# A change to a kernel

A Trainium2 kernel in raw Bass. Each change is traced through the code before it is run; then its result is given, and at the end why.

## The inputs

From the reference program:

~~~python
D_MODEL = 1024
BATCH = 1
SEQ = 256
DEPTH = 1
HEAD_DIM = D_MODEL // 8
DN_HEADS = 4
DN_DK = HEAD_DIM
DN_DV = HEAD_DIM
DN_CONV = 4
DN_CHUNK = 64
FOX_HEADS = 4
FOX_HD = HEAD_DIM
FOX_BLOCK = 128
MOE_EXPERTS = 32
MOE_TOPK = 4
MOE_FF = D_MODEL
MOE_BLOCK = 128
SWIGLU_LIMIT = 7.0
SWIGLU_ALPHA = 1.702
N_MOD = 6
RMS_EPS = 1e-6
L2_EPS = 1e-6
DN_QKV = DN_HEADS * (2 * DN_DK + DN_DV)
DN_W = DN_HEADS * DN_DV
FOX_W = FOX_HEADS * FOX_HD
IN_SIZES = (DN_QKV, DN_W, DN_HEADS, DN_HEADS, 3 * FOX_W, FOX_HEADS, D_MODEL, D_MODEL)
N_IN = sum(IN_SIZES)
kernel_name = "hybrid_deltanet_fox_moe_adaln"
_drawn_inputs = setup_inputs
def setup_inputs(seed: int = 0) -> dict:
    key = jax.random.key(seed)
    ks = jax.random.split(key, 24)
    f32 = jnp.float32
    nrm = jax.random.normal
    x = nrm(ks[0], (BATCH, SEQ, D_MODEL), f32)
    c = nrm(ks[1], (BATCH, D_MODEL), f32)
    w_ada = nrm(ks[2], (DEPTH, D_MODEL, N_MOD * D_MODEL), f32) * (0.5 * D_MODEL ** -0.5)
    b_ada = 0.02 * nrm(ks[3], (DEPTH, N_MOD * D_MODEL), f32)
    g_norm1 = 1.0 + 0.02 * nrm(ks[4], (DEPTH, D_MODEL), f32)
    w_in = nrm(ks[5], (DEPTH, D_MODEL, N_IN), f32) * D_MODEL ** -0.5
    conv_w = nrm(ks[6], (DEPTH, DN_CONV, DN_QKV), f32) * DN_CONV ** -0.5
    a_log = jnp.log(jax.random.uniform(ks[7], (DEPTH, DN_HEADS), f32, 1.0, 16.0))
    dt = jnp.exp(jax.random.uniform(ks[8], (DEPTH, DN_HEADS), f32, math.log(1e-3), math.log(1e-1)))
    dt_bias = jnp.log(jnp.expm1(dt))
    g_onorm = 1.0 + 0.02 * nrm(ks[9], (DEPTH, DN_DV), f32)
    b_fgate = jax.random.uniform(ks[10], (DEPTH, FOX_HEADS), f32, 1.0, 4.0)
    w_o_delta = nrm(ks[11], (DEPTH, DN_W, D_MODEL), f32) * DN_W ** -0.5
    w_o_fox = nrm(ks[12], (DEPTH, FOX_W, D_MODEL), f32) * FOX_W ** -0.5
    w_out = nrm(ks[13], (DEPTH, D_MODEL, D_MODEL), f32) * D_MODEL ** -0.5
    g_norm2 = 1.0 + 0.02 * nrm(ks[14], (DEPTH, D_MODEL), f32)
    w_router = nrm(ks[15], (DEPTH, D_MODEL, MOE_EXPERTS), f32) * D_MODEL ** -0.5
    b_router = 0.01 * nrm(ks[16], (DEPTH, MOE_EXPERTS), f32)
    w_gate_up = nrm(ks[17], (DEPTH, MOE_EXPERTS, D_MODEL, 2 * MOE_FF), f32) * D_MODEL ** -0.5
    b_gate_up = 0.01 * nrm(ks[18], (DEPTH, MOE_EXPERTS, 2 * MOE_FF), f32)
    w_down = nrm(ks[19], (DEPTH, MOE_EXPERTS, MOE_FF, D_MODEL), f32) * MOE_FF ** -0.5
    b_down = 0.01 * nrm(ks[20], (DEPTH, MOE_EXPERTS, D_MODEL), f32)
    g_final = 1.0 + 0.02 * nrm(ks[21], (D_MODEL,), f32)
    return {"x": x, "c": c, "w_ada": w_ada, "b_ada": b_ada, "g_norm1": g_norm1, "w_in": w_in,
            "conv_w": conv_w, "a_log": a_log, "dt_bias": dt_bias, "g_onorm": g_onorm, "b_fgate": b_fgate,
            "w_o_delta": w_o_delta, "w_o_fox": w_o_fox, "w_out": w_out, "g_norm2": g_norm2,
            "w_router": w_router, "b_router": b_router, "w_gate_up": w_gate_up, "b_gate_up": b_gate_up,
            "w_down": w_down, "b_down": b_down, "g_final": g_final}
def setup_inputs(seed=0):
    import zlib
    import numpy as np
    out = dict(_drawn_inputs(seed))
    spreads = {}
    factors = {'g_norm1': 2.874,
     'g_onorm': 4.882,
     'b_gate_up': 55.644,
     'b_down': 64.0,
     'g_final': 7.412,
     'g_norm2': 6.842,
     'b_router': 7.585}
    for name, (base, spread) in spreads.items():
        noise = np.random.default_rng([zlib.crc32(name.encode()), seed]).standard_normal(out[name].shape)
        drawn = base * np.exp(spread * noise) if base else spread * noise
        out[name] = __import__('jax').numpy.asarray(drawn.astype(out[name].dtype))
    for name, factor in factors.items():
        out[name] = (out[name] * factor).astype(out[name].dtype)
    return out
~~~

## The kernel

This version passes the check below. Parts that the changes do not touch are left out, as marked.

~~~python
from contextlib import ExitStack
import concourse.bass as bass
from concourse import mybir
F32 = mybir.dt.float32
U32 = mybir.dt.uint32
F32R = mybir.dt.float32r
ALU = mybir.AluOpType
ACT = mybir.ActivationFunctionType
AX = mybir.AxisListType
P = 128
BIG = 1e30
def mask_columns():
    kept = [("ident", P), ("iota_slot", 64), ("iota_expert", 32), ("rms_eps", 1), ("ones", P), ("before", P),
            ("bias_row", 64), ("fold", 32)]
    early = [("cum_chunk", P), ("suffix_chunk", P), ("cum_all_ones", 2 * P),
             ("outside_strict", P), ("outside_incl_t", P), ("fox_open", P), ("fox_outside", P)]
# ... lines 17 to 19 left out
        at, d = 0, {}
# ... lines 21 to 25 left out
def layer_kernel(nc, x, c, w_ada, b_ada, g_norm1, w_in, conv_w, a_log, dt_bias, g_onorm, b_fgate,
                 w_o_delta, w_o_fox, w_out, g_norm2, w_router, b_router, w_gate_up, b_gate_up,
                 w_down, b_down, g_final, kept_masks, early_masks, out):
    T, D = x.shape[1], x.shape[2]
    KD = D // P
    TT = T // P
    HD = g_onorm.shape[1]
    H = a_log.shape[1]
    CH = 64
    NCH = T // CH
    E = w_router.shape[2]
# ... lines 37 to 44 left out
    UNIT = 2048
    NSTREAM = 8
    LEVELS = 6
# ... lines 48 to 54 left out
    (KEPT, NKEPT), (EARLY, NEARLY) = mask_columns()
    with ExitStack() as ctx:
# ... lines 57 to 59 left out
        kept_at = -(-nc.sbuf_base // 32) * 32
# ... lines 61 to 65 left out
        ps = ctx.enter_context(nc.psum_tensor("ps", [P, 8, 512], F32))
        def rounded(name, at, n):
            return nc.alloc_sbuf_tensor_at(name, [P, n], F32R, offset=at)[:, :]
        sems = {}
        def S(name):
            if name not in sems:
                sems[name] = ctx.enter_context(nc.semaphore(name))
            return sems[name]
        flat = ring[:, :, :].rearrange("p u n -> p (u n)")
        def arena(at, n):
            return flat[:, NSTREAM * UNIT + at:NSTREAM * UNIT + at + n]
        def keep(at, n):
            return kept[:, at:at + n]
# ... lines 79 to 85 stand in the diff
        up_a = keep(7680, 512)
        sig_a = act_t = keep(8192, 512)
# ... lines 88 to 94 left out
        mod = keep(o + 128, 48)
# ... lines 96 to 101 left out
        xg = keep(o + 2793, 1024).rearrange("p (k c) -> p k c", k=KD)
        assert o + 2793 + 1024 <= PERSIST
# ... lines 104 to 115 stand in the diff
        mod_rows = keep(8704, 512)
        small_t = keep(9216, 256)
# ... lines 118 to 144 stand in the diff
        w_t = dec_a
        state = Lm[:, 0]
# ... lines 147 to 154 stand in the diff
        def em(name, w=None):
# ... lines 156 to 163 left out
        s12 = sm(24).rearrange("p (t c) -> p t c", t=TT)
        alog_b, dt_b, fg_b = sm(4), sm(4), sm(4)
        beta = sm(8).rearrange("p (t h) -> p t h", t=TT)
        y8, ab8, e8, u8, l8, g8 = [sm(16).rearrange("p (t h) -> p t h", t=TT) for _ in range(6)]
        ea = sm(4)
        cums = sm(48).rearrange("p (a t h) -> p a t h", a=3, t=TT)
        bx = sm(8).rearrange("p (t h) -> p t h", t=TT)
        kdf = sm(8).rearrange("p (t h) -> p t h", t=TT)
        eg = sm(16).rearrange("p (h n) -> p h n", h=H)
# ... lines 173 to 198 left out
        def vec(name, i=0, n=1):
            return vecs[:, BCVEC[name] + i:BCVEC[name] + i + n]
# ... lines 201 to 207 left out
        def wait_past_first(eng, sem, count):
            if not (isinstance(count, int) and count == 0):
                eng.wait_ge(sem, count)
        def bank(b, a=0, n=512):
            return ps[:, b, a:a + n]
        win3 = w_in[0].rearrange("(k p) n -> p k n", p=P)
        def ada_unit(part, k):
# ... lines 215 to 222 stand in the diff
            return [(name, u, win_unit(col + 256 * u)) for u in us]
        UNITS = ada_part(0) + win_part("dn", 0, range(6))
        UNITS += ada_part(1, (0, 1)) + win_part("fqk", COL_FOX, (0, 1, 2)) + ada_part(1, (2, 3, 4))
        UNITS += win_part("fqk", COL_FOX, (3,)) + ada_part(1, (5,)) + win_part("fv", COL_FOX + 2 * W, (0, 1))
# ... lines 227 to 236 stand in the diff
        SUMMED_NAMES = [f"ada{part}" for part in SUMMED]
        USED_AT = {}
# ... lines 239 to 243 left out
        WHOLE = 1
# ... lines 245 to 256 stand in the diff
        def unit_r(n):
            return lo_slots[n % NSTREAM]
        def unit_arrived(pe, name, i):
            n = UNIT_AT[(name, i)]
            pe.wait_ge(S(f"slot_in{n % NSTREAM}"), 16 * (n // NSTREAM + 1))
            return unit_sb(n)
# ... lines 263 to 267 left out
        def _(sp):
# ... lines 269 to 300 left out
            def load_gu(e, par, v, k0=0, kk=4, refill=False):
                s0 = par * KD + 4 * v + k0
                sp.dma_start(flat[:, s0 * UNIT:(s0 + kk) * UNIT].rearrange("p (k n) -> p k n", k=kk),
                             gu_rows(e, v)[:, k0:k0 + kk, :]).then_inc(
                    expert_chunk_sem(s0 if kk == 2 and not refill else par * KD + 4 * v), 16)
            def dn_rows(e, j):
                return w_down[0, e, j * 4 * P:(j + 1) * 4 * P, :].rearrange("(p k) n -> p (k n)", k=4)
            def load_dn(e, par, j):
                if j == 1:
                    sp.dma_start(flat[:, 18 * UNIT:20 * UNIT], dn_rows(e, 1)).then_inc(S("dn_high_in"), 16)
                elif par == 0:
# ... lines 312 to 329 stand in the diff
            sp.wait_ge(S("ya_ps"), 4)
            load_gu(0, 0, 0, 0, 2)
            load_gu(1, 1, 1, 0, 2)
            sp.wait_ge(S("merged_ready"), 4)
            load_gu(1, 1, 0, 0, 2)
            sp.wait_ge(S("out_ps"), 2)
# ... lines 336 to 341 stand in the diff
            def next_gu(I, i, par, vs=range(2)):
# ... lines 343 to 416 left out
        def _(pe):
            def mm(dst, lhsT, rhs, start, stop):
                return pe.matmul(dst, lhsT, rhs, start=start, stop=stop, skip_group_check=True)
# ... lines 420 to 519 left out
            def project(name, u, ms=(0, 1)):
                n = nproj[0]
                b = n % 2
                if (name, u) in SPLIT:
                    last = project_split(name, u, ms)
                    if ms[-1] == 1:
                        last.then_inc(S("unit_used"), 1)
# ... lines 527 to 531 left out
                for m in ms:
# ... lines 533 to 539 stand in the diff
                    nproj[0] += 1
# ... lines 541 to 551 left out
            last.then_inc(S("small_ps"), 1)
# ... lines 553 to 566 stand in the diff
            last.then_inc(S("cums_ps"), 1)
# ... lines 568 to 587 left out
            for t in range(TT):
                for h in range(H):
# ... lines 590 to 596 stand in the diff
            last.then_inc(S("tok_ps"), 1)
# ... lines 598 to 662 left out
            last.then_inc(S("fox_ps"), 1)
# ... lines 664 to 684 stand in the diff
                            2: lambda: fox_branch(0), 3: lambda: ada_over_rows(2, 6)}
            for n in range(NCH):
# ... lines 687 to 705 left out
                elif n % 2:
                    cols = rows if n == 1 else slice(0, P)
# ... lines 708 to 711 left out
                if n == 2:
                    pe.wait_ge(S("obT_ready"), 1)
                between_vnew[n]()
            pe.wait_ge(S("yb_taken"), 1)
# ... lines 716 to 735 stand in the diff
# ... lines 736 to 743 left out
            def raw_logits(half):
# ... lines 745 to 747 left out
                if half == 1:
# ... lines 749 to 762 stand in the diff
# ... lines 763 to 769 left out
            pe.wait_ge(S("gt2b_ready"), 1)
# ... lines 771 to 927 left out
        def _(act):
# ... lines 929 to 948 left out
            link(A(rstd, bank(5, 0, T), ACT.Ln, scale=1.0 / D, bias=km("rms_eps")))
# ... lines 950 to 960 stand in the diff
                    else:
                        act.wait_ge(S("unit_used"), USED_AT[SPLIT[prev]])
                A(hi_buf_r(n)[:, :, cols], w[:, :, cols], ACT.Copy).then_inc(S("split_hi"), 1)
# ... lines 964 to 976 left out
            def take(name, u):
                n = nproj[0]
                nproj[0] += 1
                ahead = n - WHOLE + 2
                if 2 <= ahead < BEFORE_GATES:
                    split_hi(ahead, 0)
                    split_hi(ahead, 1)
                if name == "dn":
                    return
                act.wait_ge(S("unit_used"), USED_AT[(name, u)])
                src = bank(n % 2).rearrange("p (m n) -> p m n", m=2)
                f = {"z": ACT.Silu, "gates": ACT.Sigmoid}.get(name, ACT.Copy)
                if name == "fv":
                    dst = fv[:, :, 256 * u:256 * u + 256]
                else:
                    dst = {"fqk": fqk, "z": zT, "gates": gates}[name][:, 2 * u:2 * u + 2, :]
                A(dst, src, f).then_inc(S("proj_taken"), 1)
# ... lines 994 to 999 left out
            A(small_t[0:12, :], ps[0:12, 2, 0:T], ACT.Copy).then_inc(S("small_t_ready"), 1)
# ... lines 1001 to 1017 stand in the diff
                    S("qk_sq_ready"), 1)
# ... lines 1019 to 1025 stand in the diff
                last = A(tmp[:, i * 512:(i + 1) * 512], bank(b), ACT.Ln, bias=km("rms_eps"))
            last.then_inc(S("qk_ss_taken"), 1)
            act.wait_ge(S("qk_ss_taken"), 1)
            for half in range(2):
                dst = tmp[:, half * 1024:(half + 1) * 1024]
                A(dst, dst, ACT.Exp, scale=-0.5).then_inc(S("qk_rstd"), 1)
            take("fv", 0)
# ... lines 1033 to 1042 stand in the diff
                split_hi(n, 0)
                split_hi(n, 1)
            take("gates", 0)
            for s in range(1, LEVELS):
# ... lines 1047 to 1054 stand in the diff
                        for h in range(H):
# ... lines 1056 to 1058 left out
                if s == 4:
                    act.wait_ge(S("fox_ps"), 3)
                    A(fox_pt0[:, 0:2, :], ps[:, 2, :].rearrange("p (h n) -> p h n", h=2), ACT.Copy)
                    A(fox_pt0[:, 2:4, :], ps[:, 7, :].rearrange("p (h n) -> p h n", h=2), ACT.Copy).then_inc(
                        S("fox_pt_ready"), 1)
                if s == 5:
# ... lines 1065 to 1086 stand in the diff
                    last = A(u_sb[:, t, h, :], bank(3 + t, h * P, P), ACT.Square,
                             accum_out=oss[:, t, h:h + 1])
# ... lines 1089 to 1095 stand in the diff
                dst = h2tok[:, t, 512 * b:512 * b + 512].rearrange("s (k p) -> s p k", k=4)
                return A(dst, runs_of(bank(2 * t + b)), ACT.Copy)
            for b in range(2):
# ... lines 1099 to 1101 left out
                for t in range(TT):
# ... lines 1103 to 1119 stand in the diff
            for t in range(TT):
# ... lines 1121 to 1173 left out
        def _(dve):
# ... lines 1175 to 1249 left out
            add_rows(1, 3)
# ... lines 1251 to 1278 stand in the diff
            dve.wait_ge(S("cums_taken"), 1)
# ... lines 1280 to 1290 left out
            for half in range(2):
# ... lines 1292 to 1294 left out
                if half == 0:
                    STT(v, v, SCALE, r, ALU.mult, ALU.mult).then_inc(S("unit_qk"), 1)
                else:
                    TTn(v, v, r, ALU.mult).then_inc(S("unit_qk"), 1)
            dve.wait_ge(S("unit_qk"), 2)
            dve.wait_ge(S("cums_ps"), 2)
            for t in range(TT):
                for h in range(H):
                    row = bank(3 + h // 2, (h % 2) * T + t * P, P)
                    STT(dec_l[:, t, h, :], row, cums[:, 0, t, h:h + 1], em("outside_strict"), ALU.subtract, ALU.add)
# ... lines 1305 to 1313 stand in the diff
                           ALU.mult)
# ... lines 1315 to 1320 left out
            for t in range(TT):
                last = per_head(vb[:, t], 3 + t, beta[:, t, :])
# ... lines 1323 to 1329 stand in the diff
                               ALU.mult, ALU.mult)
# ... lines 1331 to 1395 left out
            for n in range(NCH):
                t, r = n // 2, (n % 2) * CH
                rows = slice(r, r + CH)
                if n > 0:
                    dve.wait_ge(S("ws_ps"), n)
                    TTn(vnew[rows, t], u_sb[rows, t], ps[rows, 2, :].rearrange("p (h n) -> p h n", h=H),
                        ALU.subtract).then_inc(S("vnew_ready"), 1)
                if n < 2:
                    add_rows(2, 4 + 2 * n)
                if n < NCH - 1:
# ... lines 1406 to 1408 left out
                    else:
                        for h in range(H):
# ... lines 1411 to 1416 stand in the diff
                        take_yb(0)
# ... lines 1418 to 1427 left out
            link(STT(A2, mod[:, 32:40], 1.0, vec("g2", 0, KD), ALU.add, ALU.mult))
# ... lines 1429 to 1453 stand in the diff
                dve.wait_ge(S("out_ps"), g + 1)
                for m in (2 * g, 2 * g + 1):
                    STT(xT[:, m, :], bank((5, 6, 7, 4)[g], (m % 2) * T, T), mod[:, 16 + m:17 + m],
                        xT[:, m, :], ALU.mult, ALU.add).then_inc(S("x1_ready"), 1)
                if g == 2:
                    dve.wait_ge(S("ss_half"), 1)
                    TS(x1_eps, x1_ss[:, :, 0], 1.0 / D, EPS, ALU.mult, ALU.add).then_inc(S("x1_eps_ready"), 1)
# ... lines 1461 to 1593 left out
            def normed(t, d):
                cols = slice(512 * d, 512 * d + 512)
# ... lines 1596 to 1601 left out
                normed(0, t)
# ... lines 1603 to 1618 stand in the diff
            for half in range(2):
                hi, lo = slice(64 * half, 64 * half + E), slice(64 * half + E, 64 * half + 2 * E)
# ... lines 1621 to 1626 stand in the diff
# ... lines 1627 to 1634 left out
    same = (r // 64) == (q // 64)
# ... lines 1636 to 1649 left out
        for name, (at, w) in d.items():
# ... lines 1651 to 1671 left out
~~~

## The check

Each version is built for the chip and then run in the instruction-level simulator with its race detector on. The run must end, and the outputs must be finite and agree with the reference within bounds. A version can fail by a data race, a semaphore race, a deadlock, NaN or inf, wrong values, a read of memory that it has not written, or a refusal by the build. The simulator fills memory that was never written with NaN and refuses most reads of bytes that still belong to an earlier tile. The race detector takes semaphore waits and drains, with what follows from them, as order. Queue order serves between TensorE's matmuls and transposes, except in the row-tile case below; on another engine it does not order a compute instruction's write after an earlier compute instruction's read, whatever the distance. It also counts as data races, when nothing orders them, two engines on one PSUM bank and 32-partition quadrant, reads included; two matmuls from different row tiles of one tiling mode into one bank and quadrant; and two Pool instructions in which different Q7 cores both read or both write the same 16 partitions, the cores being counted from each operand's start partition. A wait on an engine's compute instruction covers its earlier compute instructions. Most reads of SBUF or PSUM bytes last written under another tensor's name are refused, padding included.

## Change 1, to the kernel above

~~~diff
--- before.py
+++ after.py
@@ -79,7 +79,7 @@
         def arena_r(name, at, n):
             return rounded(name, ring_at + 4 * (NSTREAM * UNIT + at), n)
         h2tok = keep(0, 2048).rearrange("p (t d) -> p t d", t=TT)
-        bias_raw = keep(2048, 1024).rearrange("p (b n) -> p b n", b=2)
+        bias_raw = keep(0, 1024).rearrange("p (b n) -> p b n", b=2)
         dn_kept = keep(2048, 2 * UNIT)
         ypair = keep(6144, 1024)
         gate_a = keep(7168, 512)
@@ -104,12 +104,12 @@
         act_t_last = keep(o + 2281, 512)
         xtok = keep(0, 2048).rearrange("p (t d) -> p t d", t=TT)
         xT = keep(6144, 2048).rearrange("p (k n) -> p k n", k=KD)
-        hT = keep(4096, 2048).rearrange("p (k n) -> p k n", k=KD)
         hT_hi_r = rounded("hT_hi", kept_at + 4 * 4096, 2048).rearrange("p (k n) -> p k n", k=KD)
         hT_lo_r = rounded("hT_lo", kept_at + 4 * 2048, 2048).rearrange("p (k n) -> p k n", k=KD)
         hT_first = keep(0, 2048).rearrange("p (k n) -> p k n", k=KD)
-        bias_hi_r = rounded("bias_hi", kept_at + 4 * 3072, 1024).rearrange("p (b n) -> p b n", b=2)
-        merged = keep(4096, 2048).rearrange("p (k n) -> p k n", k=KD)
+        bias_hi_r = rounded("bias_hi", kept_at + 4 * 1024, 1024).rearrange("p (b n) -> p b n", b=2)
+        merged_hi_r = rounded("merged_hi", kept_at + 4 * 4096, 2048).rearrange("p (k n) -> p k n", k=KD)
+        merged_lo_r = rounded("merged_lo", kept_at, 2048).rearrange("p (k n) -> p k n", k=KD)
         gt2b = keep(2048, 1024).rearrange("p (k n) -> p k n", k=KD)
         x1sq = keep(3072, 1024).rearrange("p (t n) -> p t n", t=TT)
         run_rows = keep(o + 2793, 512)
@@ -118,27 +118,27 @@
         fox_e0 = keep(0, 512).rearrange("p (h n) -> p h n", h=H)
         fox_e1 = keep(512, 1024).rearrange("p (h n) -> p h n", h=H)
         fox_p0 = keep(1536, 512).rearrange("p (h n) -> p h n", h=H)
-        fox_p1 = arena(10276, 1024).rearrange("p (h n) -> p h n", h=H)
+        fox_p1 = arena(10240, 1024).rearrange("p (h n) -> p h n", h=H)
         fox_pt0 = keep(0, 1024).rearrange("p (h n) -> p h n", h=H)
         fox_pt1 = keep(1024, 512).rearrange("p (h n) -> p h n", h=H)
         gates = arena(0, 4096).rearrange("p (m n) -> p m n", n=T)
         zT = arena(4096, 1024).rearrange("p (m n) -> p m n", n=T)
-        qkv = arena(8228, 3072).rearrange("p (m n) -> p m n", n=T)
+        qkv = arena(8192, 3072).rearrange("p (m n) -> p m n", n=T)
         qn, kn, vT = qkv[:, 0:4, :], qkv[:, 4:8, :], qkv[:, 8:12, :]
-        fqk = arena(11300, 2048).rearrange("p (m n) -> p m n", n=T)
-        fv = arena(13348, 1024).rearrange("p (t n) -> p t n", t=TT)
-        masks_early = arena(14372, NEARLY)
-        gb = arena(16292, 2048).rearrange("p (t h n) -> p t h n", t=TT, h=2 * H)
-        kbx = arena(18340, 1024).rearrange("p (t h n) -> p t h n", t=TT, h=H)
-        vb = arena(19364, 1024).rearrange("p (t h n) -> p t h n", t=TT, h=H)
+        fqk = arena(11264, 2048).rearrange("p (m n) -> p m n", n=T)
+        fv = arena(13312, 1024).rearrange("p (t n) -> p t n", t=TT)
+        masks_early = arena(14336, NEARLY)
+        gb = arena(16384, 2048).rearrange("p (t h n) -> p t h n", t=TT, h=2 * H)
+        kbx = arena(18432, 1024).rearrange("p (t h n) -> p t h n", t=TT, h=H)
+        vb = arena(19456, 1024).rearrange("p (t h n) -> p t h n", t=TT, h=H)
         kd = arena(20480, 1024).rearrange("p (t h n) -> p t h n", t=TT, h=H)
         attn_t = arena(21504, 1024).rearrange("p (t h n) -> p t h n", t=TT, h=H)
         tmp = arena(22528, 2048)
         Lm = arena(5120, 1024).rearrange("p (t h n) -> p t h n", t=TT, h=H)
         Mm = arena(6144, 1024).rearrange("p (t h n) -> p t h n", t=TT, h=H)
         Rm = arena(7168, 1024).rearrange("p (t h n) -> p t h n", t=TT, h=H)
-        Xm = arena(16292, 1024).rearrange("p (t h n) -> p t h n", t=TT, h=H)
-        Um = arena(17316, 1024).rearrange("p (t h n) -> p t h n", t=TT, h=H)
+        Xm = arena(16384, 1024).rearrange("p (t h n) -> p t h n", t=TT, h=H)
+        Um = arena(17408, 1024).rearrange("p (t h n) -> p t h n", t=TT, h=H)
         dec_l = arena(22528, 1024).rearrange("p (t h n) -> p t h n", t=TT, h=H)
         dec_a = arena(23552, 1024).rearrange("p (t h n) -> p t h n", t=TT, h=H)
         u_sb = dec_l
@@ -147,8 +147,10 @@
         vnew = Mm
         o_sb = Rm
         exg = keep(o + 1257, 1024).rearrange("p (h n) -> p h n", h=H)
-        oaT = arena(11264, 1024).rearrange("p (h n) -> p h n", h=H)
-        obT = arena(10240, 1024).rearrange("p (h n) -> p h n", h=H)
+        oaT_hi_r = arena_r("oaT_hi", 9216, 1024).rearrange("p (h n) -> p h n", h=H)
+        oaT_lo_r = arena_r("oaT_lo", 8192, 1024).rearrange("p (h n) -> p h n", h=H)
+        obT_hi_r = arena_r("obT_hi", 10240, 1024).rearrange("p (h n) -> p h n", h=H)
+        obT_lo_r = arena_r("obT_lo", 11264, 1024).rearrange("p (h n) -> p h n", h=H)
         def km(name):
             a, w = KEPT[name]
             return masks_kept[:, a:a + w]
@@ -215,8 +217,9 @@
             return w_ada[0, k * P:(k + 1) * P, part * UNIT:(part + 1) * UNIT], None
         def win_unit(col):
             return win3[:, :, col:col + 256], ("p (k n) -> p k n", dict(k=KD))
-        def rows_unit(w, r0, kk):
-            return (w[0, r0:r0 + kk * P, :].rearrange("(k p) n -> p k n", p=P), ("p (k n) -> p k n", dict(k=kk)))
+        def columns_unit(w, col, n):
+            kk = UNIT // n
+            return (w[0].rearrange("(k p) n -> p k n", p=P)[:, :, col:col + n], ("p (k n) -> p k n", dict(k=kk)))
         def ada_part(part, ks=range(KD)):
             return [(f"ada{part}", k, ada_unit(part, k)) for k in ks]
         def win_part(name, col, us):
@@ -227,10 +230,9 @@
         UNITS += ada_part(1, (6, 7)) + win_part("z", COL_Z, (0, 1))
         UNITS += win_part("gates", COL_GATES, range(5)) + ada_part(2, range(3))
         UNITS += win_part("gates", COL_GATES, range(5, 8)) + ada_part(2, range(3, KD))
-        UNITS += [("wo_fox", u, rows_unit(w_o_fox, 256 * u, 2)) for u in range(2)]
-        UNITS += [("wo_delta", u, rows_unit(w_o_delta, 256 * u, 2)) for u in range(2)]
-        wout3 = w_out[0].rearrange("(k p) n -> p k n", p=P)
-        UNITS += [("w_out", u, (wout3[:, :, 256 * u:256 * u + 256], ("p (k n) -> p k n", dict(k=KD)))) for u in range(4)]
+        UNITS += [("wo_fox", u, columns_unit(w_o_fox, 512 * u, 512)) for u in range(2)]
+        UNITS += [("wo_delta", u, columns_unit(w_o_delta, 512 * u, 512)) for u in range(2)]
+        UNITS += [("w_out", u, columns_unit(w_out, 256 * u, 256)) for u in range(4)]
         NUNITS = len(UNITS)
         UNIT_AT = {(name, i): n for n, (name, i, _) in enumerate(UNITS)}
         SUMMED = (1, 2)
@@ -245,12 +247,21 @@
         SPLIT = [("dn", u) for u in range(WHOLE, 6)] + [("fqk", u) for u in range(4)]
         SPLIT += [("fv", u) for u in range(2)] + [("z", u) for u in range(2)]
         BEFORE_GATES = len(SPLIT)
-        SPLIT += [("gates", u) for u in range(6)]
-        HI_BUF = [n % 2 for n in range(BEFORE_GATES)] + [0, 1, 1, 1, 2, 2]
+        SPLIT += [("gates", u) for u in range(8)]
+        AFTER_GATES = len(SPLIT)
+        SPLIT += [("wo_fox", u) for u in range(2)] + [("wo_delta", u) for u in range(2)]
+        SPLIT += [("w_out", u) for u in range(4)]
+        SPLIT_AT = {unit: n for n, unit in enumerate(SPLIT)}
+        HI_BUF = [n % 2 for n in range(BEFORE_GATES)] + [0, 1, 1, 1, 2, 2, 3, 4] + [3, 4] * 4
         HI_PREV = [max([j for j in range(n) if HI_BUF[j] == b], default=None) for n, b in enumerate(HI_BUF)]
-        hi_bufs = [arena_r(f"w_hi{b}", at, UNIT) for b, at in enumerate((0, UNIT, 22528))]
+        hi_bufs = [arena_r(f"w_hi{b}", at, UNIT) for b, at in enumerate((0, UNIT, 22528, 14336, 12288))]
+        def split_rows(n):
+            return 4 if SPLIT[n][0] in ("wo_fox", "wo_delta") else KD
         def hi_buf_r(n):
-            return hi_bufs[HI_BUF[n]].rearrange("p (k n) -> p k n", k=KD)
+            return hi_bufs[HI_BUF[n]].rearrange("p (k n) -> p k n", k=split_rows(n))
+        def split_half(n, m):
+            w = UNIT // split_rows(n) // 2
+            return slice(m * w, (m + 1) * w)
         def unit_sb(n):
             return ring[:, n % NSTREAM, :]
         lo_slots = [rounded(f"w_lo{k}", ring_at + 4 * UNIT * k, UNIT) for k in range(NSTREAM)]
@@ -312,18 +323,17 @@
                     sp.dma_start(flat[:, 16 * UNIT:18 * UNIT], dn_rows(e, 0)).then_inc(S("dn_even_in"), 16)
                 else:
                     sp.dma_start(dn_kept, dn_rows(e, 0)).then_inc(S("dn_odd_in"), 16)
-            last_before = UNIT_AT[("wo_fox", 0)]
-            for n in range(KD + 6, last_before + 1):
+            first_branch = UNIT_AT[("wo_fox", 0)]
+            for n in range(KD + 6, first_branch + 1):
                 stream(n)
             sp.wait_ge(S("fox_ps"), 5)
             load_dn(0, 0, 0)
-            load_gu(1, 1, 1, 2, 2)
-            for n in range(last_before + 1, NUNITS):
+            for n in range(first_branch + 1, NUNITS):
                 stream(n)
-            assert UNIT_AT[("wo_fox", 0)] % NSTREAM == 6 and NUNITS % NSTREAM == 6
+            assert first_branch % NSTREAM == 6 and NUNITS % NSTREAM == 6
             sp.wait_ge(S("oT_ps"), 1)
             load_dn(0, 0, 1)
-            sp.wait_ge(S("oaT_ready"), 1)
+            sp.wait_ge(S("oaT_ready"), 2)
             load_gu(1, 1, 0, 2, 2)
             sp.wait_ge(S("yb_ps"), 4)
             load_gu(0, 0, 1, 2, 2)
@@ -336,6 +346,7 @@
             load_gu(0, 0, 0, 2, 2)
             sp.wait_ge(S("out_ps"), 4)
             load_gu(0, 0, 1, 0, 2)
+            load_gu(1, 1, 1, 2, 2)
             sp.wait_ge(S("gt2_ps"), 1)
             sp.wait_ge(S("rstd_ready"), 2)
             load_dn(1, 1, 0)
@@ -533,7 +544,7 @@
                     for k in range(KD):
                         if n == 0 and m == 0 and k % 4 == 0:
                             pe.wait_ge(S("hT_low" if k == 0 else "hT_high"), 1)
-                        lhsT, rhs = w[:, k, m * P:(m + 1) * P], (hT_first if n < WHOLE else hT)[:, k, :]
+                        lhsT, rhs = w[:, k, m * P:(m + 1) * P], hT_first[:, k, :]
                         last = mm(bank(b, m * T, T), lhsT, rhs, k == 0, k == KD - 1)
                 if ms[-1] == 1:
                     last.then_inc(S("unit_used"), 1)
@@ -553,14 +564,14 @@
             project("fqk", 1)
             project("fqk", 2)
             pe.wait_ge(S("early_in"), 16)
-            pe.wait_ge(S("g8_ready"), 1)
+            pe.wait_ge(S("decay_steps"), 4)
             for t in range(TT):
                 mm(bank(2, 288 + 8 * t, 8), em("cum_chunk"), g8[:, t, :], True, True)
                 mm(bank(2, 304 + 8 * t, 8), em("suffix_chunk"), g8[:, t, :], True, True)
             mm(bank(2, 320, 8), em("cum_all_ones", P), g8[:, 0, :], True, True)
             mm(bank(2, 328, 8), em("cum_all_ones", P), g8[:, 1, :], True, False)
             mm(bank(2, 328, 8), km("ones"), g8[:, 0, :], False, True).then_inc(S("cums_ps"), 1)
-            pe.wait_ge(S("gb_ready"), 1)
+            pe.wait_ge(S("decay_steps"), 5)
             for h in range(H):
                 for t in range(TT):
                     last = mm(bank(3 + h // 2, (h % 2) * T + t * P, P), gb[:, t, h, :], em("cum_chunk"), True, True)
@@ -590,7 +601,7 @@
                     last = pe.transpose(bank((2, 7)[t], h * P, P), kn[:, h, t * P:(t + 1) * P], ident)
             last.then_inc(S("tok_ps"), 1)
             pe.wait_ge(S("dec_ready"), 1)
-            pe.wait_ge(S("exg_ready"), 1)
+            pe.wait_ge(S("decay_acts"), 4)
             for t in range(TT):
                 for h in range(H):
                     last = pe.transpose(bank(3 + t, h * P, P), vT[:, h, t * P:(t + 1) * P], ident)
@@ -664,21 +675,33 @@
             pe.wait_ge(S("uw_taken"), 1)
             pe.wait_ge(S("uw_taken"), 2)
             pe.wait_ge(S("qd_ready"), 1)
-            pe.wait_ge(S("hT_whole"), 1)
-            def branch_column(w, o, b, m):
-                for k in range(H):
-                    last = mm(bank(b, (m % 2) * T, T), w[k // 2][:, k % 2, m * P:(m + 1) * P], o[:, k, :],
-                              k == 0, k == H - 1)
+            def split_products(dst, name, u, ms, nk, mov_hi, mov_lo, hi_wait, lo_wait, early=()):
+                n = SPLIT_AT[(name, u)]
+                hi = hi_buf_r(n)
+                lo = unit_r(UNIT_AT[(name, u)]).rearrange("p (k n) -> p k n", k=split_rows(n))
+                cols = [slice((m * P) % (UNIT // nk), (m * P) % (UNIT // nk) + P) for m in ms]
+                begun = False
+                for ks in (early, [k for k in range(nk) if k not in early]):
+                    for j, c in enumerate(cols):
+                        pe.wait_ge(S("split_lo"), 2 * n + 1 + c.start // (UNIT // nk // 2))
+                        for k in ks:
+                            hi_wait(k)
+                            for stat in (hi, lo):
+                                last = mm(dst(j), stat[:, k, c], mov_hi[:, k, :], not begun, False)
+                                begun = True
+                lo_wait()
+                for j, c in enumerate(cols):
+                    for k in range(nk):
+                        last = mm(dst(j), hi[:, k, c], mov_lo[:, k, :], False, k == nk - 1)
                 return last
-            def out_branch(w, o, b, g, sem):
-                for m in (2 * g, 2 * g + 1):
-                    last = branch_column(w, o, b, m)
-                last.then_inc(S(sem), 1)
+            def branch_columns(name, b, ms, hi_wait=lambda k: None, lo_wait=lambda: None):
+                o_hi, o_lo = {"wo_fox": (obT_hi_r, obT_lo_r), "wo_delta": (oaT_hi_r, oaT_lo_r)}[name]
+                return split_products(lambda j: bank(b, (ms[j] % 2) * T, T), name, ms[0] // 4, ms, H, o_hi, o_lo,
+                                      hi_wait, lo_wait)
             def fox_branch(g):
-                wf = [unit_arrived(pe, "wo_fox", u).rearrange("p (k n) -> p k n", k=2) for u in range(2)]
                 if g < 2:
                     pe.wait_ge(S("proj_taken"), nproj[0] - 7 + g)
-                out_branch(wf, obT, g % 2, g, "yb_ps")
+                branch_columns("wo_fox", g % 2, (2 * g, 2 * g + 1)).then_inc(S("yb_ps"), 1)
             between_state = {1: lambda: project("gates", LEVELS, (1,)), 2: lambda: project("gates", LEVELS + 1, (1,)),
                              3: lambda: fox_branch(1)}
             between_vnew = {0: lambda: project("gates", LEVELS, (0,)), 1: lambda: project("gates", LEVELS + 1, (0,)),
@@ -716,20 +739,21 @@
             fox_branch(2)
             mod_transposes(2, 6)
             pe.wait_ge(S("yb_taken"), 2)
-            wf = [unit_arrived(pe, "wo_fox", u).rearrange("p (k n) -> p k n", k=2) for u in range(2)]
-            branch_column(wf, obT, 1, 6)
+            branch_columns("wo_fox", 1, (6,))
             pe.wait_ge(S("on_ready"), 1)
             for h in range(H):
                 for t in range(TT):
                     last = pe.transpose(bank((2, 7)[h // 2], (h % 2) * T + t * P, P), o_sb[:, t, h, :], ident)
             last.then_inc(S("oT_ps"), 1)
-            branch_column(wf, obT, 1, 7).then_inc(S("yb_ps"), 1)
-            wd = [unit_arrived(pe, "wo_delta", u).rearrange("p (k n) -> p k n", k=2) for u in range(2)]
-            pe.wait_ge(S("oaT_ready"), 1)
+            branch_columns("wo_fox", 1, (7,)).then_inc(S("yb_ps"), 1)
             for g in range(4):
                 if g >= 2:
                     pe.wait_ge(S("ya_taken"), g - 1)
-                out_branch(wd, oaT, 3 + g % 2, g, "ya_ps")
+                def hi_wait(k):
+                    pe.wait_ge(S("oaT_hi_ready"), k // 2 + 1)
+                def lo_wait():
+                    pe.wait_ge(S("oaT_ready"), 2)
+                branch_columns("wo_delta", 3 + g % 2, (2 * g, 2 * g + 1), hi_wait, lo_wait).then_inc(S("ya_ps"), 1)
                 if g == 1:
                     pe.wait_ge(S("lpart_ready"), 1)
                     mm(bank(2, 0, E), km("ones"), lpart, True, True).then_inc(S("lconst_ps"), 1)
@@ -749,14 +773,13 @@
                     last.then_inc(S("logits_ps"), 1)
             pe.wait_ge(S("mod_cols_taken"), 3)
             for g in range(4):
-                wo = unit_arrived(pe, "w_out", g).rearrange("p (k n) -> p k n", k=KD)
-                for m in (2 * g, 2 * g + 1):
-                    for k in range(KD):
-                        if m == 0 and k % 2 == 0:
-                            pe.wait_ge(S("merged_ready"), k // 2 + 1)
-                        last = mm(bank((5, 6, 7, 4)[g], (m % 2) * T, T), wo[:, k, (m % 2) * P:(m % 2) * P + P],
-                                  merged[:, k, :], k == 0, k == KD - 1)
-                last.then_inc(S("out_ps"), 1)
+                def hi_wait(k):
+                    pe.wait_ge(S("merged_hi_ready"), k // 2 + 1)
+                def lo_wait():
+                    pe.wait_ge(S("merged_ready"), 4)
+                split_products(lambda j: bank((5, 6, 7, 4)[g], j * T, T), "w_out", g, (2 * g, 2 * g + 1), KD,
+                               merged_hi_r, merged_lo_r, hi_wait, lo_wait, range(6) if g == 0 else ()).then_inc(
+                    S("out_ps"), 1)
                 if g > 0:
                     token_sums(g - 1)
                 if g == 2:
@@ -950,11 +973,23 @@
             A(rstd, rstd, ACT.Exp, scale=-0.5).then_inc(S("rstd_ready"), 1)
             def split_hi(n, m):
                 name, u = SPLIT[n]
-                w = unit_arrived(act, name, u).rearrange("p (k n) -> p k n", k=KD)
-                cols = slice(m * P, (m + 1) * P)
+                w = unit_arrived(act, name, u).rearrange("p (k n) -> p k n", k=split_rows(n))
+                cols = split_half(n, m)
                 prev = HI_PREV[n]
-                if HI_BUF[n] == 2 and prev is None:
+                if n >= AFTER_GATES:
+                    before, v = SPLIT[prev]
+                    if before == "gates":
+                        act.wait_ge(S("unit_used"), USED_AT[SPLIT[prev]])
+                    elif before == "w_out":
+                        act.wait_ge(S("out_ps"), v + 1)
+                    else:
+                        act.wait_ge(S({"wo_fox": "yb_ps", "wo_delta": "ya_ps"}[before]), 2 * v + 2)
+                elif HI_BUF[n] == 2 and prev is None:
                     act.wait_ge(S("attn_ready"), 1)
+                elif HI_BUF[n] == 3:
+                    act.wait_ge(S("M_ready"), LEVELS - 1)
+                elif HI_BUF[n] == 4:
+                    act.wait_ge(S("fox_ps"), 5)
                 elif prev is not None:
                     if m == 0 and name != "fv" and SPLIT[prev][0] != "fv":
                         act.wait_ge(S("half_used"), prev + 1)
@@ -1001,17 +1036,17 @@
             for u in range(3):
                 silu_qkv(u)
             take("fqk", 0)
-            act.wait_ge(S("s12_ready"), 1)
-            A(beta, s12[:, :, 0:4], ACT.Sigmoid).then_inc(S("beta_ready"), 1)
+            act.wait_ge(S("decay_steps"), 1)
+            A(beta, s12[:, :, 0:4], ACT.Sigmoid).then_inc(S("decay_acts"), 1)
             for u in range(3, 5):
                 silu_qkv(u)
             link(silu_qkv(5))
-            act.wait_ge(S("y8_ready"), 1)
+            act.wait_ge(S("decay_steps"), 2)
             A(ea, alog_b, ACT.Exp)
-            A(e8, ab8, ACT.Exp, scale=-1.0).then_inc(S("e8_ready"), 1)
+            A(e8, ab8, ACT.Exp, scale=-1.0).then_inc(S("decay_acts"), 1)
             take("fqk", 1)
-            act.wait_ge(S("u8_ready"), 1)
-            A(l8, u8, ACT.Ln).then_inc(S("l8_ready"), 1)
+            act.wait_ge(S("decay_steps"), 3)
+            A(l8, u8, ACT.Ln).then_inc(S("decay_acts"), 1)
             for half in range(2):
                 A(tmp[:, half * 1024:(half + 1) * 1024],
                   qkv[:, 4 * half:4 * half + 4, :].rearrange("p h n -> p (h n)"), ACT.Square).then_inc(
@@ -1019,7 +1054,7 @@
             take("fqk", 2)
             act.wait_ge(S("cums_ps"), 2)
             link(A(exg.rearrange("p (b h) n -> p b (h n)", b=2), ps[:, 3:5, :], ACT.Exp))
-            A(eg, exg[:, :, CH - 1:T:CH], ACT.Copy).then_inc(S("exg_ready"), 1)
+            A(eg, exg[:, :, CH - 1:T:CH], ACT.Copy).then_inc(S("decay_acts"), 1)
             take("fqk", 3)
             act.wait_ge(S("qk_ss_ps"), 2)
             for i, b in enumerate((2, 7, 5, 6)):
@@ -1033,10 +1068,10 @@
             take("fv", 1)
             act.wait_ge(S("cums_taken"), 1)
             link(A(bx, cums[:, 0, :, 0:H], ACT.Exp))
-            A(kdf, cums[:, 1, :, 0:H], ACT.Exp).then_inc(S("bx_ready"), 1)
+            A(kdf, cums[:, 1, :, 0:H], ACT.Exp).then_inc(S("decay_acts"), 1)
             act.wait_ge(S("dec_ready"), 1)
             A(dec_l, dec_l, ACT.Exp, scale=-1.0)
-            A(dec_a, dec_a, ACT.Exp).then_inc(S("decay_ready"), 1)
+            A(dec_a, dec_a, ACT.Exp).then_inc(S("decay_acts"), 1)
             take("z", 0)
             take("z", 1)
             for n in range(BEFORE_GATES, BEFORE_GATES + 2):
@@ -1047,8 +1082,7 @@
                 act.wait_ge(S("R_ps"), s)
                 A(Rm[:, 0], bank(2).rearrange("p (h n) -> p h n", h=H), ACT.Copy)
                 A(Rm[:, 1], bank(7).rearrange("p (h n) -> p h n", h=H), ACT.Copy).then_inc(S("R_ready"), 1)
-                if s < LEVELS - 1:
-                    split_hi(BEFORE_GATES + s + 1, 0)
+                split_hi(BEFORE_GATES + s + 1, 0)
                 if s == 3:
                     act.wait_ge(S("fox_max_ready"), 1)
                     for t in range(TT):
@@ -1065,22 +1099,28 @@
                     act.wait_ge(S("fox_ps"), 4)
                     A(fox_pt1, bank(2).rearrange("p (h n) -> p h n", h=H), ACT.Copy).then_inc(S("fox_pt_ready"), 1)
                 take("gates", s)
-                if s < LEVELS - 1:
-                    split_hi(BEFORE_GATES + s + 1, 1)
+                split_hi(BEFORE_GATES + s + 1, 1)
             act.wait_ge(S("uw_ps"), 1)
             A(u_sb[CH:P, 0], ps[CH:P, 2, :].rearrange("p (h n) -> p h n", h=H), ACT.Copy)
             A(u_sb[:, 1], bank(7).rearrange("p (h n) -> p h n", h=H), ACT.Copy).then_inc(S("uw_taken"), 1)
             act.wait_ge(S("uw_ps"), 2)
             A(w_t, ps[:, 3:5, :].rearrange("p t (h n) -> p t h n", h=H), ACT.Copy).then_inc(S("uw_taken"), 1)
             act.wait_ge(S("fox_ps"), 5)
-            A(obT, ps[:, 5:7, :].rearrange("p b (h n) -> p (b h) n", h=2), ACT.Copy).then_inc(S("obT_ready"), 1)
-            take("gates", LEVELS)
-            take("gates", LEVELS + 1)
-            act.wait_ge(S("hT_whole"), 1)
+            A(obT_hi_r, ps[:, 5:7, :].rearrange("p b (h n) -> p (b h) n", h=2), ACT.Copy).then_inc(
+                S("obT_hi_ready"), 1)
+            def split_unit(name, u):
+                for m in range(2):
+                    split_hi(SPLIT_AT[(name, u)], m)
+            split_unit("gates", LEVELS + 1)
             for q in range(4):
                 act.dma_start(bias_raw[E * q:E * q + E, :, :],
                               b_gate_up[0].rearrange("e (b h n) -> e h b n", b=2, h=2)[:, q // 2]).then_inc(
                     S("bias_in"), 16)
+            take("gates", LEVELS)
+            split_unit("wo_fox", 0)
+            take("gates", LEVELS + 1)
+            split_unit("wo_fox", 1)
+            split_unit("wo_delta", 0)
             for t in range(TT):
                 act.wait_ge(S("o_ps"), t + 1)
                 for h in range(H):
@@ -1089,7 +1129,22 @@
             link(last)
             A(oss, oss, ACT.Sqrt, scale=1.0 / HD, bias=km("rms_eps")).then_inc(S("oss_ready"), 1)
             A(ssum[:, 0:1], km("rms_eps"), ACT.Sqrt)
-            act.wait_ge(S("bias_split"), 5)
+            split_hi(SPLIT_AT[("wo_delta", 1)], 0)
+            for j in range(2):
+                act.wait_ge(S("oaT_raw"), j + 1)
+                A(oaT_hi_r[:, 2 * j:2 * j + 2, :], zT[:, 2 * j:2 * j + 2, :], ACT.Copy).then_inc(S("oaT_hi_ready"), 1)
+            split_hi(SPLIT_AT[("wo_delta", 1)], 1)
+            def take_merged(g):
+                ms = slice(2 * g, 2 * g + 2)
+                act.wait_ge(S("merged_raw"), g + 1)
+                A(merged_hi_r[:, ms, :], gates[:, ms, :], ACT.Copy).then_inc(S("merged_hi_ready"), 1)
+            take_merged(0)
+            take_merged(1)
+            split_unit("w_out", 0)
+            take_merged(2)
+            take_merged(3)
+            for u in range(1, 4):
+                split_unit("w_out", u)
             def runs_of(a):
                 return a.rearrange("s (p k) -> s p k", k=4)
             def take_h2tok(t, b):
@@ -1103,17 +1158,15 @@
                     last = A(x1sq[:, t, :], bank(2 * t + b), ACT.Square, accum_out=x1_ss[:, t, b:b + 1])
                 if b == 0:
                     last.then_inc(S("ss_half"), 1)
-                    for t in range(TT):
-                        last = take_h2tok(t, 0)
-                    last.then_inc(S("h2tok_taken"), 1)
             link(last)
             act.wait_ge(S("x1_eps_ready"), 1)
             for t in range(TT):
                 last = A(x1_rstd[:, t:t + 1], x1_ss[:, t, 1:2], ACT.Sqrt, scale=1.0 / D, bias=x1_eps[:, t:t + 1])
             last.then_inc(S("rstd_ready"), 1)
-            for t in range(TT):
-                last = take_h2tok(t, 1)
-            last.then_inc(S("h2tok_taken"), 1)
+            for b in range(2):
+                for t in range(TT):
+                    last = take_h2tok(t, b)
+                last.then_inc(S("h2tok_taken"), 1)
             act.wait_ge(S("gt2_ps"), 1)
             A(gt2_row.rearrange("p (b n) -> p b n", b=2), ps[:, 6:8, :], ACT.Copy).then_inc(S("gt2_taken"), 1)
             act.wait_ge(S("top_ready"), 1)
@@ -1251,28 +1304,28 @@
             dve.wait_ge(S("conv_ready"), 6)
             dve.wait_ge(S("small_ps"), 2)
             ins = CP(s12, bank(2, 256, 24).rearrange("p (t c) -> p t c", t=TT))
-            ins.then_inc(S("s12_ready"), 1)
-            dve.wait_ge(S("s12_ready"), 1)
+            ins.then_inc(S("decay_steps"), 1)
+            dve.wait_ge(S("decay_steps"), 1)
             dve.wait_ge(S("narrow_in"), 80)
             TTn(y8[:, :, 0:4], s12[:, :, 4:8], dt_b.unsqueeze(1).to_broadcast([P, TT, H]), ALU.add)
             link(STT(y8[:, :, 4:8], s12[:, :, 8:12], -1.0, fg_b.unsqueeze(1).to_broadcast([P, TT, H]),
                      ALU.mult, ALU.subtract))
-            STT(ab8, y8, -1.0, y8, ALU.mult, ALU.max).then_inc(S("y8_ready"), 1)
-            dve.wait_ge(S("e8_ready"), 1)
+            STT(ab8, y8, -1.0, y8, ALU.mult, ALU.max).then_inc(S("decay_steps"), 1)
+            dve.wait_ge(S("decay_acts"), 2)
             ins = TS(u8, e8, 1.0, None, ALU.add)
-            ins.then_inc(S("u8_ready"), 1)
-            dve.wait_ge(S("u8_ready"), 1)
+            ins.then_inc(S("decay_steps"), 1)
+            dve.wait_ge(S("decay_steps"), 3)
             link(STT(ab8, u8, 1.0, e8, ALU.subtract, ALU.subtract))
             link(dve.reciprocal(g8, u8))
             link(TTn(g8, g8, ab8, ALU.mult))
             link(STT(y8, y8, 0.0, g8, ALU.max, ALU.subtract))
-            dve.wait_ge(S("l8_ready"), 1)
+            dve.wait_ge(S("decay_acts"), 3)
             link(TTn(y8, y8, l8, ALU.add))
             STT(g8[:, :, 0:4], y8[:, :, 0:4], -1.0, ea.unsqueeze(1).to_broadcast([P, TT, H]), ALU.mult, ALU.mult)
             ins = TS(g8[:, :, 4:8], y8[:, :, 4:8], -1.0, None, ALU.mult)
-            ins.then_inc(S("g8_ready"), 1)
-            dve.wait_ge(S("g8_ready"), 1)
-            CP(gb, g8.unsqueeze(3).to_broadcast([P, TT, 2 * H, P])).then_inc(S("gb_ready"), 1)
+            ins.then_inc(S("decay_steps"), 1)
+            dve.wait_ge(S("decay_steps"), 4)
+            CP(gb, g8.unsqueeze(3).to_broadcast([P, TT, 2 * H, P])).then_inc(S("decay_steps"), 1)
             dve.wait_ge(S("cums_ps"), 1)
             ins = CP(cums.rearrange("p a t h -> p (a t h)"), bank(2, 288, 48))
             ins.then_inc(S("cums_taken"), 1)
@@ -1305,9 +1358,9 @@
                     last = STT(dec_a[:, t, h, :], row, cums[:, 0, t, h:h + 1], em("outside_incl_t"),
                                ALU.subtract, ALU.subtract)
             last.then_inc(S("dec_ready"), 1)
-            dve.wait_ge(S("exg_ready"), 1)
-            dve.wait_ge(S("bx_ready"), 1)
-            dve.wait_ge(S("beta_ready"), 1)
+            dve.wait_ge(S("decay_acts"), 4)
+            dve.wait_ge(S("decay_acts"), 5)
+            dve.wait_ge(S("decay_acts"), 1)
             link(TTn(bx, bx, beta, ALU.mult))
             def per_head(dst, b, f):
                 return TTn(dst, bank(b).rearrange("p (h n) -> p h n", h=H), f.unsqueeze(2).to_broadcast([P, H, P]),
@@ -1323,7 +1376,7 @@
             last.then_inc(S("tok_taken"), 1)
             take_mod_rows(1, 5)
             dve.wait_ge(S("pairs_ps"), 1)
-            dve.wait_ge(S("decay_ready"), 1)
+            dve.wait_ge(S("decay_acts"), 6)
             for t in range(TT):
                 for h in range(H):
                     last = STT(Lm[:, t, h, :], bank((2, 7)[t], h * P, P), beta[:, t, h:h + 1], dec_l[:, t, h, :],
@@ -1411,6 +1464,10 @@
                             last = STT(state[:, h, :], state[:, h, :], eg[:, h, n:n + 1], bank(7, h * P, P),
                                        ALU.mult, ALU.add)
                     last.then_inc(S("state_ready"), 1)
+                    if n == 0:
+                        dve.wait_ge(S("obT_hi_ready"), 1)
+                        TTn(obT_lo_r, ps[:, 5:7, :].rearrange("p b (h n) -> p (b h) n", h=2),
+                            obT_hi_r.bitcast(F32), ALU.subtract).then_inc(S("obT_ready"), 1)
                     if n < 2:
                         add_rows(2, 5 + 2 * n)
                     else:
@@ -1429,25 +1486,32 @@
             take_yb(2)
             dve.wait_ge(S("oT_ps"), 1)
             for j, b in enumerate((2, 7)):
-                last = STT(oaT[:, 2 * j:2 * j + 2, :], bank(b).rearrange("p (h n) -> p h n", h=2), vec("go"),
-                           zT[:, 2 * j:2 * j + 2, :], ALU.mult, ALU.mult)
-            last.then_inc(S("oaT_ready"), 1)
+                STT(zT[:, 2 * j:2 * j + 2, :], bank(b).rearrange("p (h n) -> p h n", h=2), vec("go"),
+                    zT[:, 2 * j:2 * j + 2, :], ALU.mult, ALU.mult).then_inc(S("oaT_raw"), 1)
+            for j in range(2):
+                hs = slice(2 * j, 2 * j + 2)
+                dve.wait_ge(S("oaT_hi_ready"), j + 1)
+                TTn(oaT_lo_r[:, hs, :], zT[:, hs, :], oaT_hi_r[:, hs, :].bitcast(F32), ALU.subtract).then_inc(
+                    S("oaT_ready"), 1)
             take_yb(3)
             TTn(wrout, wrout, A2.unsqueeze(2).to_broadcast([P, KD, E]), ALU.mult)
             link(TTn(wrout_runs, wrout_runs, B2_runs.unsqueeze(2).to_broadcast([P, KD, E]), ALU.mult))
             dve.tensor_reduce(lpart, wrout_runs.rearrange("p k e -> p e k"), AX.X, ALU.add).then_inc(
                 S("lpart_ready"), 1)
+            CP(gt2b, mod[:, 40:48].unsqueeze(2).to_broadcast([P, KD, P])).then_inc(S("gt2b_ready"), 1)
             dve.wait_ge(S("bias_split"), 5)
-            CP(gt2b, mod[:, 40:48].unsqueeze(2).to_broadcast([P, KD, P])).then_inc(S("gt2b_ready"), 1)
             for g in range(4):
                 ms = slice(2 * g, 2 * g + 2)
                 dve.wait_ge(S("ya_ps"), g + 1)
-                TTn(merged[:, ms, :], bank(3 + g % 2).rearrange("p (m n) -> p m n", m=2), gates[:, ms, :],
+                TTn(gates[:, ms, :], bank(3 + g % 2).rearrange("p (m n) -> p m n", m=2), gates[:, ms, :],
                     ALU.mult).then_inc(S("ya_taken"), 1)
                 dve.wait_ge(S("yb_taken"), g + 1)
                 dve.wait_ge(S("ya_taken"), g + 1)
-                TTn(merged[:, ms, :], merged[:, ms, :], gates[:, 8 + 2 * g:10 + 2 * g, :], ALU.add).then_inc(
-                    S("merged_ready"), 1)
+                TTn(gates[:, ms, :], gates[:, ms, :], gates[:, 8 + 2 * g:10 + 2 * g, :], ALU.add).then_inc(
+                    S("merged_raw"), 1)
+                dve.wait_ge(S("merged_hi_ready"), g + 1)
+                TTn(merged_lo_r[:, ms, :], gates[:, ms, :], merged_hi_r[:, ms, :].bitcast(F32),
+                    ALU.subtract).then_inc(S("merged_ready"), 1)
             dve.wait_ge(S("lconst_ps"), 1)
             TTn(lconst, bank(2, 0, E), brout, ALU.add)
             for g in range(4):
@@ -1603,16 +1667,17 @@
             normed(1, 1)
         @block.gpsimd
         def _(pool):
-            for n, (name, u) in enumerate(SPLIT):
-                lo = unit_sb(UNIT_AT[(name, u)]).rearrange("p (k n) -> p k n", k=KD)
-                lo_r = unit_r(UNIT_AT[(name, u)]).rearrange("p (k n) -> p k n", k=KD)
+            def split_lo(n):
+                name, u = SPLIT[n]
+                lo = unit_sb(UNIT_AT[(name, u)]).rearrange("p (k n) -> p k n", k=split_rows(n))
+                lo_r = unit_r(UNIT_AT[(name, u)]).rearrange("p (k n) -> p k n", k=split_rows(n))
                 for m in range(2):
-                    cols = slice(m * P, (m + 1) * P)
+                    cols = split_half(n, m)
                     pool.wait_ge(S("split_hi"), 2 * n + m + 1)
                     pool.tensor_tensor(lo_r[:, :, cols], lo[:, :, cols], hi_buf_r(n)[:, :, cols].bitcast(F32),
                                        ALU.subtract).then_inc(S("split_lo"), 1)
-            pool.wait_ge(S("unit_used"), USED_AT[SPLIT[-1]])
-            pool.tensor_tensor(hT, hT_hi_r.bitcast(F32), hT_lo_r.bitcast(F32), ALU.add).then_inc(S("hT_whole"), 1)
+            for n in range(SPLIT_AT[("wo_delta", 0)]):
+                split_lo(n)
             pool.wait_ge(S("bias_in"), 64)
             pool.tensor_copy(bias_hi_r, bias_raw).then_inc(S("bias_split"), 1)
             pool.wait_ge(S("bias_split"), 1)
@@ -1621,6 +1686,9 @@
                 pool.tensor_copy(bias_r[hi], bias_raw[hi]).then_inc(S("bias_split"), 1)
                 pool.tensor_tensor(bias_r[lo], bias_raw[lo], bias_hi_r[lo].bitcast(F32), ALU.subtract).then_inc(
                     S("bias_split"), 1)
+            pool.wait_ge(S("bias_split"), 5)
+            for n in range(SPLIT_AT[("wo_delta", 0)], len(SPLIT)):
+                split_lo(n)
             pool.wait_ge(S("logits_ps"), 1)
             pool.memset(ypair, 0.0).then_inc(S("zeroed"), 1)
             pool.wait_ge(S("zeroed"), 1)
~~~

### Trace

1. The diff, hunk by hunk.
- Layout: `bias_raw` moves to kept[0,1024), `bias_hi_r` to kept[1024,2048); `hT`, `merged` go; `merged_hi_r` kept[4096,6144), `merged_lo_r` kept[0,2048).
- Arena: `qkv` 8192, `fox_p1` 10240, `fqk` 11264, `fv` 13312, `masks_early` 14336, `gb`/`Xm` 16384, `Um` 17408, `kbx` 18432, `vb` 19456; `oaT_lo` 8192, `oaT_hi` 9216, `obT_hi` 10240, `obT_lo` 11264.
- `columns_unit`; SPLIT grows to all gates, wo_fox, wo_delta, w_out; hi buffers 3 (14336) and 4 (12288).
- SP: `load_gu(1,1,1,2,2)` moves after `out_ps` 4; `oaT_ready` wait becomes 2.
- PE: `split_products`; waits on `split_lo`, `oaT_hi_ready`, `merged_hi_ready`.
- ACT: new `split_hi` waits, `obT_hi`, `oaT_hi`, `merged_hi` copies, bias DMA moves, `bias_split` 5 wait removed, `take_h2tok` moved.
- Eight semaphores merge into `decay_steps` (DVE) and `decay_acts` (ACT).
- DVE: `obT_lo`, in-place `zT` and `gates`, `oaT_lo`, `merged_lo`; `gt2b` copy moves before `bias_split` 5.
- Pool: `split_lo` in two runs, `hT_whole` removed.

2. Merged semaphores. `decay_steps`: s12 1, ab8 2, u8 3, g8 4, gb 5, all from DVE; ACT waits 1, 2, 3, PE waits 4, 5. `decay_acts`: beta 1, e8 2, l8 3, eg 4, kdf 5, dec_a 6; DVE waits 2, 3, 4, 5, 1, 6, PE waits 4. One engine feeds each, and every count names the old producer.

3. SPLIT indices. dn 1..5 give 5, plus 4+2+2: BEFORE_GATES = 13, gates 13..20, wo_fox 21, 22, wo_delta 23, 24, w_out 25..28. HI_BUF from 19: 3, 4, 3, 4, ... ACT split order: gates 0, 1, then s+1 = 2..6, gates 7, wo_fox 0, 1, wo_delta 0, 1, w_out 0..3, which is SPLIT order, so `split_hi` = 2n+m+1 holds.

4. Hi buffer reuse. n=19 overwrites `masks_early` after `M_ready` LEVELS-1; n=20 overwrites `fqk`[12288..]/`fv` after `fox_ps` 5. n=21, 22 wait `unit_used` of gates 6, 7. n=23: prev wo_fox 0, `yb_ps` 2 (fox_branch 0, 1 use u = ms[0]//4 = 0). n=24: `yb_ps` 4. n=25, 26: `ya_ps` 2, 4. n=27, 28: `out_ps` 1, 2. Each count but `M_ready` is the last PE reader. The last readers of `masks_early` and the `M_ready` increments are in lines left out.

5. Is there a cycle around `split_unit("wo_delta", 0)`? It waits `yb_ps` 2, from `between_state[3]`, before ACT's `o_ps` waits. fox_branch(1) needs `proj_taken` (take gates 7, issued earlier) and `split_lo` 2·21+2 = 44, from n=21, also earlier. `split_hi(wo_delta 1, 0)` waits `yb_ps` 4, which needs `on_ready`, which follows `oss_ready`, incremented just before it. DVE's `take_yb(3)` now sits after `oaT_hi_ready` 2; ACT reaches that after `yb_ps` 4, before which PE's `yb_taken` waits are 1, 2 only. No cycle in the printed lines.

6. ya/merged chain. DVE g waits `merged_hi_ready` g+1. ACT: merged 0, 1, then w_out 0 (`ya_ps` 2), merged 2, 3. PE g=2 waits `ya_taken` 1 and `split_lo` 49, 50 (n=24, before take_merged 0). PE at g==1 waits `lpart_ready`, incremented before DVE's loop. w_out 1 waits `ya_ps` 4, w_out 2 waits `out_ps` 1, which needs only n=25. The chain advances.

7. Accumulation. `start` is `not begun`: only the first matmul in the bank clears bits. The Trainium skill, PSUM — Partial Sum Buffer, states that later groups on disjoint columns then find bits clear and overwrite. dst(0) is columns 0..255, dst(1) 256..511: disjoint. For `(6,)` then `(7,)` in bank 1, column 6's group is complete before the second start clears bits, and data stays. Shapes: wo units are [P,4,512], `cols` (m·128)%512, half = start//256; w_out [P,8,256], half = start//128. Products hi·hi + lo·hi + hi·lo are all summed.

8. The ring versus the arena. Slot s ≥ 8 is arena (s−8)·2048. `load_gu(1,1,1,2,2)`: s0 = 14, arena [12288,16384), exactly hi buffers 4 and 3; it now waits `out_ps` 4, the last reader. `load_gu(1,1,0,2,2)`: slots 10, 11, arena [4096,8192): `zT` is last read by the `oaT_lo` TTn, covered by `oaT_ready` 2. `load_gu(1,1,1,0,2)`: slots 12, 13, arena [8192,12288), all four oaT/obT halves; waits `ya_ps` 4. `load_gu(1,1,0,0,2)`: arena [0,4096), `gates`, after `merged_ready` 4. `load_dn(0,0,0)` covers arena [16384,20480), `load_dn(0,0,1)` [20480,24576), with unchanged waits. `load_gu(0,0,1,2,2)` writes slots 6, 7, wo_fox lo halves, after `yb_ps` 4, which follows `split_lo` 46. The body of `stream` is left out.

9. obT. ACT copies banks 5, 6 to `obT_hi`; DVE reads the same banks after `obT_hi_ready`, so the two engines never meet. PE waits `obT_ready` 1 at n==2, before fox_branch(0). Earlier PE writes to banks 5, 6 in the n=0, 1 trips would have been unordered against the old ACT copy too; `ada_over_rows` runs at n=3, after that wait. `fox_p1` under `obT_hi` and `fqk` under `obT_lo` are read before `fox_ps` 5.

10. `bias_raw` DMA into kept[0,2048) range. The earlier tenants are `xtok`, `hT_first`, `fox_e*`, `fox_p0`, `fox_pt0`, `fox_pt1`. ACT waits `fox_ps` 5 before the DMAs, covering PE's reads. Pool writes `bias_hi_r` after `bias_in` 64, inheriting that order. `bias_raw` is written under its own view by the four DMAs before Pool reads it.

11. `merged_lo` over `bias_raw`/`bias_hi`: DVE waits `bias_split` 5 before the loop. `h2tok` over `merged_lo`: ACT lost its `bias_split` wait, but `take_h2tok` now follows `x1_eps_ready` and the b=1 token sums, which PE issues after the g=3 products; ACT's wait in lines 1099 to 1101 is left out. `merged_hi_ready` inherits `bias_split` 5 through `merged_raw`.

12. `gt2b` at kept[2048,3072) is `hT_lo`, last read by gates 7; `merged_hi` is `hT_hi`. DVE has waited `oT_ps`, a later PE instruction than gates 7, so both overwrites are ordered. The removed `hT_whole` waits on PE and ACT guarded `hT` and the old places of `bias_raw` and `bias_hi_r`.

13. Same-engine neighbours. DVE's in-place `zT` STT is read by its TTn after `oaT_hi_ready`, which follows `oaT_raw`. `gates` in place: `ya_taken` wait between the two writes, `merged_hi_ready` before the third. `oaT_lo`/`oaT_hi` overwrite `qn`/`kn` after `oT_ps`. On Pool, `bias_split` 5 separates the partition-offset bias ops from the next `split_lo`. F32R outputs from ACT, DVE and matmul operands hi/lo are SBUF; each DVE op has at most one PSUM input.

14. Weighing. No printed line leaves a race, a cycle or a foreign read open. The riskiest new access is the DMA of `load_gu(1,1,1,2,2)` over hi buffers 3 and 4, closed by `sp.wait_ge(S("out_ps"), 4)`. Residual risk lies in hidden readers of `masks_early`, `stream`'s waits and the semaphore count. The forecast is a pass.

Verdict before the run: it passes the check (chance of passing: 66 in 100).

### Result

The version passed the check. It also gave the right result on a Trainium2 chip.

## Why change 1 passed

A near version failed with a data race:

~~~text
RaceCondition: Serialization hazard (Pool instruction with Q7 core 0 reading SBUF partitions 32-47 then Pool instruction with Q7 core 2 reading SBUF partitions 32-47): the earlier instruction is Pool instruction #54 and engine Pool is only synchronized with Pool instructions through #52 when the current instruction issues; two Q7 cores both reading, or both writing, the same 16 SBUF partitions at the same time can corrupt data and hang the Pool engine (seen on trn2 hardware). Make the Pool engine wait for the earlier instruction's completion before it issues the current one.
Earlier instruction:
[cut]
~~~

From that version to this one:

~~~diff
--- before.py
+++ after.py
@@ -1687,4 +1687,5 @@
                 pool.tensor_tensor(bias_r[lo], bias_raw[lo], bias_hi_r[lo].bitcast(F32), ALU.subtract).then_inc(
                     S("bias_split"), 1)
+            pool.wait_ge(S("bias_split"), 5)
             for n in range(SPLIT_AT[("wo_delta", 0)], len(SPLIT)):
                 split_lo(n)
~~~

The weakest place was the Pool queue. The change adds a second run of `split_lo` directly behind the bias ops. Those work on partition slices: `hi` is `slice(64 * half, 64 * half + E)` and `lo` is `slice(64 * half + E, 64 * half + 2 * E)`. With E = 32, `lo` starts at partition 32, then 96.

The rule comes from the message and the check: two Pool instructions in which different Q7 cores both read the same 16 partitions race, cores being counted from each operand's start partition. The `tensor_tensor` on `[lo]` of half 0 has core 0 on partitions 32-47; a full-height instruction has core 2 there. The earlier instruction, #54, is that subtract: Pool's wait on `bias_split` 1 covers the copy into `bias_hi_r`, #52, and the subtract is the second instruction behind it. The later one is the first full-height instruction after it, the first `split_lo` subtract, whose only wait is on `split_hi`.

`pool.wait_ge(S("bias_split"), 5)` closes it: one copy plus two ops in each of two halves make 5 increments. In the kernel before the change, `pool.wait_ge(S("logits_ps"), 1)` followed the bias ops and likely carried that order.

The Trainium skill, GPSIMD Engine Reference, agrees that consecutive Pool instructions are no barrier between cores. On trn2 this has been seen to corrupt data and hang the engine, as the message says; the near version was not run on a chip.

The trace in hindsight. Step 13 decided it: it named `bias_split` 5 as what separates the partition-offset bias ops from the next `split_lo`. Step 14 ranked `load_gu(1,1,1,2,2)` as the riskiest access instead; a version without its `out_ps` 4 wait is not shown. Step 1 miscounts: eleven semaphores, not eight, merge into `decay_steps` and `decay_acts`, five and six as step 2 lists them. Step 6 gives PE's g=2 both `split_lo` 49 and 50; its columns start at 0 and 128, so g=2 waits for 49 only and g=3 for 50. Neither slip touches the outcome. Steps 4 (readers of `masks_early`, `M_ready`), 8 (`stream`), 9 (PE writes to banks 5 and 6, the readers of `fox_p1` and `fqk`), 10 (what `fox_ps` 5 covers) and 11 (ACT's wait before `take_h2tok`) rested on left-out lines. The pass settles them for the check, together with the semaphore count and the absence of a cycle.

To carry over. When a change places a new Pool instruction behind Pool instructions whose operands start at a partition other than 0, check that Pool waits for the completion of those earlier instructions, or drains; a wait on another engine's semaphore helps only if that engine had waited for them, itself or through other engines' waits.
